# A change to a kernel

A Trainium2 kernel in raw Bass. Each change is traced through the code before it is run; then its result is given, and at the end why.

## The inputs

From the reference program:

~~~python
D_MODEL = 1024
BATCH = 1
SEQ = 256
DEPTH = 1
SB_HEADS = 8
SB_HEAD_DIM = 64
SB_WIDTH = SB_HEADS * SB_HEAD_DIM
SB_BLOCK = 128
POOL_WINDOWS = (2, 4, 8, 16)
POOL_GROUPS = 4
POOL_GROUP_DIM = 64
POOL_WIDTH = POOL_GROUPS * POOL_GROUP_DIM
GM_GROUPS = 4
GM_GROUP_DIM = 64
GM_WIDTH = GM_GROUPS * GM_GROUP_DIM
GM_CHUNK = 128
N_BRANCH = 3
D_FF = 4 * D_MODEL
RMS_EPS = 1e-6
IN_SIZES = (SB_WIDTH, SB_WIDTH, SB_WIDTH, POOL_WIDTH, GM_WIDTH, GM_WIDTH, N_BRANCH * D_MODEL)
D_IN = sum(IN_SIZES)
IN_SPLITS = tuple(int(s) for s in np.cumsum(IN_SIZES)[:-1])
DEPTH_2 = 2
N_MIXERS = 2
N_CONV_LAYERS = (DEPTH_2 + 1) // 2
N_ATTN_LAYERS = DEPTH_2 // 2
N_HEADS = 16
HEAD_DIM = D_MODEL // N_HEADS
MOBA_BLOCK = 256
MOBA_TOP_K = 3
Q_CHUNK = 64
CONV_WIDTH = 31
D_FF_2 = 4 * D_MODEL
N_MOD = 6
EPS = 1e-6
_drawn_inputs = setup_inputs
def setup_inputs(seed=0):
    out = dict(first_inputs(seed))
    for name, value in second_inputs(seed + 1).items():
        if name != "x":
            out[name + "_2"] = value
    return out
def setup_inputs(seed=0):
    import zlib
    import numpy as np
    out = dict(_drawn_inputs(seed))
    spreads = {}
    factors = {'gm_gain': 4.664,
     'b_spatial': 3.01,
     'mix_norm_g_2': 3.805,
     'conv_b_in_2': 8.0,
     'conv_dw_b_2': 8.0,
     'conv_ln_g_2': 4.692,
     'conv_ln_b_2': 8.0,
     'conv_b_out_2': 8.0,
     'attn_q_norm_g_2': 8.0,
     'attn_k_norm_g_2': 8.0}
    for name, (base, spread) in spreads.items():
        noise = np.random.default_rng([zlib.crc32(name.encode()), seed]).standard_normal(out[name].shape)
        drawn = base * np.exp(spread * noise) if base else spread * noise
        out[name] = __import__('jax').numpy.asarray(drawn.astype(out[name].dtype))
    for name, factor in factors.items():
        out[name] = (out[name] * factor).astype(out[name].dtype)
    return out
~~~

## The kernel

This version passes the check below. Parts that the changes do not touch are left out, as marked.

~~~python
from contextlib import ExitStack
import numpy as np
import concourse.bass as bass
from concourse import mybir
ALU = mybir.AluOpType
ACT = mybir.ActivationFunctionType
AX = mybir.AxisListType
F32 = mybir.dt.float32
F32R = mybir.dt.float32r
I32 = mybir.dt.int32
P = 128
SEQ = 256
TT = SEQ // P
D = 1024
# ... lines 15 to 21 left out
HD = 64
# ... lines 23 to 26 left out
SCALE = HD ** -0.5
# ... lines 28 to 32 left out
U_OUT = 25
U_MLP = (29, 73, 121)
U_CIN, U_COUT = 61, 69
U_QKV, U_WO = 105, 117
N_UNITS = 153
C_ID, C_ONE, C_TRI, C_M01, C_KEEP, C_NEG, C_DIST, C_END = 0, 128, 256, 384, 512, 640, 768, 1152
PARAMS = {}
# ... lines 40 to 48 left out
def shape_constants():
# ... lines 50 to 61 left out
    inv = np.zeros((P, 2, SEQ), np.float32)
# ... lines 63 to 66 left out
def build_kernel(nc, x, w_in, w_pool, pool_scale, gm_gain, w_spatial, b_spatial, w_br_sb, w_br_pool,
# ... lines 68 to 73 left out
    with ctx:
# ... lines 75 to 77 left out
        def place(name, shape, dt=F32):
            at = size[0]
            size[0] += (nbytes(shape) + 31) // 32 * 32
            return nc.alloc_sbuf_tensor_at(name, shape, dt, offset=at)
        def area(name, n):
            start = size[0]
            size[0] += n
            def at(tile, offset, shape):
# ... lines 86 to 91 left out
        X = place("X", [P, TT, D])
# ... lines 93 to 100 left out
        stat = place("stat", [P, 352])
        zero_r = place("zero_r", [P, P], F32R)
        qk_gain = place("qk_gain", [P, 2])
        ada_area = area("ada", 16384)
        row_area = area("rows", 12288)
        acc_area = area("acc", 2048)
        big = area("big", 33792)
        assert size[0] <= nc.sbuf_usable_end
        ada_raw = ada_area("ada_raw", 0, [P, 2, 4, 512])
        ada_acc = acc_area("ada_acc", 0, [P, 512])
# ... lines 111 to 117 stand in the diff
        sqr = big("sqr", 20480, [P, 4 * SEQ])
        lo_tmp = big("lo_tmp", 24576, [P, 2, SEQ])
        prow = big("prow", 16384, [P, 4, P])
        wsrow = big("wsrow", 18432, [P, 4, P])
        gate = big("gate", 0, [P, 6, TT, 512])
        qT = big("qT", 24576, [P, 4, SEQ])
        kT = big("kT", 28672, [P, 4, SEQ])
        gm_row = big("gm_row", 20480, [P, SEQ])
        vS = ada_area("vS", 0, [P, TT, 512])
# ... lines 127 to 140 stand in the diff
        csg = big("csg", 25536, [P, 2, 2, SEQ])
        cmr = big("cmr", 29632, [P, 2, SEQ])
        cmv = acc_area("cmv", 0, [P, 2, SEQ])
        Qs = big("Qs", 0, [P, TT, D])
        Ks = big("Ks", 8192, [P, TT, D])
# ... lines 146 to 150 left out
        ps = ctx.enter_context(nc.psum_tensor("ps", [P, 8, 512], F32))
        ident = cst[:, C_ID:C_ID + P]
        ones = cst[:, C_ONE:C_ONE + P]
# ... lines 154 to 158 left out
        def par(name, j=0, n=1):
            at = PARAMS[name][0] + j
            return pcol[:, at:at + n]
        def sem(name):
            return ctx.enter_context(nc.semaphore(name))
# ... lines 164 to 167 left out
        ada_landed = [sem(f"ada_landed{i}") for i in range(2)]
        ada_step = sem("ada_step")
        ada_cols = sem("ada_cols")
        ada_kept = sem("ada_kept")
# ... lines 172 to 174 left out
        misc_in = sem("misc_in")
# ... lines 176 to 184 left out
        par_ok = sem("par_ok")
        cond_sig = sem("cond_sig")
# ... lines 187 to 195 stand in the diff
        relu_done = sem("relu_done")
        sq_done = sem("sq_done")
# ... lines 198 to 221 left out
        o_lo = sem("o_lo")
# ... lines 223 to 269 left out
        def load(sp, n, src, j=None):
# ... lines 271 to 275 left out
        def rows3(w):
            return w.rearrange("(k p) n -> p k n", p=P)
        def unit_w(pe, u, j, act_h, act_l, k0, bank, first, nk=4):
# ... lines 279 to 282 left out
            for ct in range(UNIT // nk // P):
                o = ps[:, bank + ct // 2, (ct % 2) * SEQ:(ct % 2 + 1) * SEQ]
                c = slice(ct * P, (ct + 1) * P)
                for k in range(nk):
                    mm(pe, o, wh[:, k, c], act_h[:, k0 + k], first and k == 0 and ct % 2 == 0)
                    mm(pe, o, wh[:, k, c], act_l[:, k0 + k])
                    last = mm(pe, o, wl[:, k, c], act_h[:, k0 + k])
            last.then_inc(used, 1)
        def mm(pe, o, lhs, rhs, start=False):
            return nc.tensor.matmul(o, lhs, rhs, start=start, stop=False, skip_group_check=True)
        def unit_x(pe, u, j, act_h, act_l, k0, outs, first, nk=4, cols=512):
# ... lines 294 to 298 left out
            for tt in range(TT):
                t = slice(tt * P, (tt + 1) * P)
                for c in range(parts):
                    o = outs(tt, c)
                    n = slice(c * cols, (c + 1) * cols)
                    for k in range(nk):
                        mm(pe, o, act_h[:, k0 + k, t], wh[:, k, n], first and k == 0)
# ... lines 306 to 312 stand in the diff
                if f >= 2:
                    pe.wait_ge(hT_lo, 8 * b + 2 * (f - 2) + 2)
# ... lines 315 to 330 stand in the diff
                if scale is None:
                    nc.vector.tensor_tensor(hTl[:, k], tr_bank(k), hTh[:, k].bitcast(F32),
                                            ALU.subtract).then_inc(hT_lo, 1)
                elif bias is None:
                    nc.vector.scalar_tensor_tensor(out=hTl[:, k], in0=tr_bank(k), scalar=scale(k),
# ... lines 336 to 343 stand in the diff
        def link(dve, ins):
            links["dve"] += 1
            ins.then_inc(dve_chain, 1)
            dve.wait_ge(dve_chain, links["dve"])
# ... lines 348 to 355 left out
        def rsqrt(dve, y, ss, v, a, n):
            link(dve, nc.vector.tensor_scalar(v, ss, 1.0 / n, EPS, ALU.mult, ALU.add))
            link(dve, nc.vector.tensor_scalar(y.bitcast(I32), v.bitcast(I32), 1, None,
# ... lines 359 to 382 stand in the diff
                dve.wait_ge(x_ver, 2 * norm)
            link(dve, nc.vector.scalar_tensor_tensor(out=junk2[:], in0=X[:, 1], scalar=1.0, in1=X[:, 1],
# ... lines 385 to 398 stand in the diff
            return ps[:, 2 * tt:2 * tt + 2].rearrange("p b n -> p (b n)")
        y_tmp = (junk2, sqr)
        def post_act(act, which, done):
            act.wait_ge(used, done)
            for tt in range(TT):
                nc.scalar.activation((junk, junk2)[tt][:], y_full(tt), ACT.Square,
                                     accum_out=stat[:, tt:tt + 1]).then_inc(ss_post, 1)
# ... lines 406 to 413 left out
        def add_x(dve, tt, y):
            ins = nc.vector.tensor_tensor(X[:, tt], X[:, tt], y[:], ALU.add)
            ins.then_inc(x_ver, 1)
        def gated_dve(dve, done, row):
            dve.wait_ge(used, done)
            for tt in range(TT):
                link(dve, nc.vector.tensor_tensor(y_tmp[tt][:], y_full(tt), row[:], ALU.mult))
                add_x(dve, tt, y_tmp[tt])
        def hid(t, c):
# ... lines 423 to 429 stand in the diff
                                 skip_group_check=True)
            def first(c, u, j, chunk):
                pe.wait_ge(relu_done, chunk)
                unit_w(pe, u, j, hTh, hTl, 0, 4, True)
                unit_w(pe, u + 1, j + 1, hTh, hTl, 4, 4, False)
            def second(par_, u, j, chunk):
                pe.wait_ge(hid_lo, chunk)
# ... lines 437 to 463 stand in the diff
            second(1, n + 4, n + 4, 8 * m + 8)
        def mlp_act(act, m):
            u0 = U_MLP[m]
            def relu_of(chunk):
                nc.scalar.activation(relu[:], ps[:, 4:6].rearrange("p b n -> p (b n)"),
                                     ACT.Relu).then_inc(relu_done, 1)
            def hi_of(par_, chunk):
                act.wait_ge(sq_done, chunk + 1)
                nc.scalar.activation(hid(hidh, par_).rearrange("p k n -> p (k n)"), sqr[:],
                                     ACT.Copy).then_inc(hid_hi, 1)
# ... lines 474 to 489 left out
        def mlp_pool(pool, m):
            def square(chunk, free):
                pool.wait_ge(relu_done, chunk + 1)
                if free:
                    pool.wait_ge(hid_lo, chunk)
                nc.gpsimd.tensor_tensor(sqr[:], relu[:], relu[:], ALU.mult).then_inc(sq_done, 1)
# ... lines 496 to 505 stand in the diff
                else:
                    dve.wait_ge(ada_step, step)
                    ins = nc.vector.scalar_tensor_tensor(out=ada_acc[:], in0=w, scalar=s, in1=ada_acc[:],
# ... lines 509 to 516 stand in the diff
            def lo_of(par_, chunk):
                dve.wait_ge(hid_hi, chunk + 1)
# ... lines 519 to 521 left out
            dve_step(dve, u0)
            dve_step(dve, u0 + 1)
# ... lines 524 to 539 stand in the diff
            v1, v2 = rows3(w1), rows3(w2)
            def first(n, j, c, h):
# ... lines 542 to 554 stand in the diff
                second(u0 + 4 + h, u0 + 4 + h, 0, h)
            with nc.sync.Fori(0, 3, 1) as i:
                n, s = 8 * i + (u0 + 6), u0 + 6
# ... lines 558 to 565 stand in the diff
        conv_tap = sem("conv_tap")
        qsq = big("qsq", 24576, [P, TT, 512])
        def mod_shift(layer, vec, k):
            return modT[:, (layer * 6 + vec) * 8 + k:(layer * 6 + vec) * 8 + k + 1]
        def mod_scale(layer, vec, k):
# ... lines 571 to 577 left out
        def conv_out_part(dve, k):
            dve.wait_ge(cs_sig, k + 1)
            nc.vector.scalar_tensor_tensor(out=cxc[:, k], in0=cxc[:, k], scalar=par("conv_ln_b", k),
                                           in1=csg[:, k % 2, 0], op0=ALU.add, op1=ALU.mult).then_inc(cs_y, 1)
            dve.wait_ge(hT_hi, 32 + k + 1)
            nc.vector.tensor_tensor(hTl[:, k], cxc[:, k], hTh[:, k].bitcast(F32),
                                    ALU.subtract).then_inc(hT_lo, 1)
# ... lines 585 to 592 left out
        def _(sp):
            sp.dma_start(X[:], x.rearrange("a (t p) d -> p (a t) d", p=P)).then_inc(x_in, 16)
            sp.dma_start(cst[:], consts).then_inc(cst_in, 16)
            win = rows3(w_in[0])
# ... lines 597 to 602 stand in the diff
                    n = 2304 + 512 * c
                    load(sp, U_GATE + 2 * c + h, win[:, 4 * h:4 * h + 4, n:n + 512])
            for c in range(2):
                load(sp, U_BR + c, rows3(w_br_sb[0])[:, :, 512 * c:512 * c + 512])
            load(sp, U_BR + 2, rows3(w_br_pool[0]))
            load(sp, U_BR + 3, rows3(w_br_gm[0]))
            def square(first, w):
                for c in range(2):
# ... lines 611 to 616 stand in the diff
                    load(sp, U_CIN + 2 * c + h,
                         rows3(conv_w_in_2[0])[:, :, D * h + SEQ * c:D * h + SEQ * c + SEQ])
            square(U_COUT, conv_w_out_2[0])
            mlp_sp(sp, 1, mlp_w1_2[0], mlp_w2_2[0])
# ... lines 621 to 626 left out
            for tt in range(TT):
                sp.wait_ge(x_ver, 2 * 5 + tt + 1)
                sp.dma_start(out[0, tt * P:(tt + 1) * P, :], X[:, tt]).then_inc(out_sem, 16)
            sp.wait_ge(out_sem, 32)
        @block.tensor
        def _(pe):
            pe.wait_ge(par_in, 16 * N_PAR_DMAS)
            pe.wait_ge(cst_in, 16)
            for g, (at, n) in enumerate(((0, N_MISC), (128, 96), (256, 124), (380, 124))):
                nc.tensor.transpose(ps[:, 0, at:at + n], prow[0:n, g], ident[0:n, 0:n])
            for g in range(4):
# ... lines 638 to 649 stand in the diff
            pe.wait_ge(kT_kept, 1)
            unit_x(pe, U_GV, None, hTh, hTl, 0, lambda tt, c: ps[:, 2, tt * SEQ:(tt + 1) * SEQ],
                   True, nk=8, cols=SEQ)
# ... lines 653 to 671 left out
            def values(h):
# ... lines 673 to 676 left out
                r, at = slice(HD * (h % 2), HD * (h % 2) + HD), (h // 2 % 2) * SEQ
# ... lines 678 to 680 left out
            for s in range(12):
# ... lines 682 to 698 left out
                if s == 9:
# ... lines 700 to 702 left out
                    for i in range(2):
                        last = mm(pe, ps[:, 5, i * SEQ:(i + 1) * SEQ], wpd[:, i], pp[:, i, 16:16 + SEQ], True)
                    last.then_inc(mix_done, 1)
                    pe.wait_ge(vn_ok, 1)
                    for g4 in range(4):
                        r = slice(HD * (g4 % 2), HD * (g4 % 2) + HD)
                        for tt in range(TT):
                            at = (g4 // 2) * SEQ + tt * P
                            last = mm(pe, ps[r, 6, at:at + P], gv[:, tt, g4 * HD:(g4 + 1) * HD],
                                      wsT[:, g4], True)
                    last.then_inc(mix_done, 1)
            pe.wait_ge(gate_kept, 6)
            pe.wait_ge(o_lo, 6)
            for c in range(2):
                unit_x(pe, U_BR + c, None, hidh, hidl, 0, lambda tt, _, c=c: ps[:, 2 * c + tt], True)
            pe.wait_ge(o_lo, 8)
            unit_x(pe, U_BR + 2, None, hidh, hidl, 4, lambda tt, c: ps[:, 4 + 2 * c + tt], True, nk=2)
            pe.wait_ge(br_done, 2)
# ... lines 721 to 735 stand in the diff
                    if i or layer:
# ... lines 737 to 743 stand in the diff
                                                modT[:, m:m + 1].broadcast_to([P, P]), ident,
                                                start=True, stop=True)
                    last.then_inc(row_bc, 1)
            gate_rows(0)
            norm_pe(pe, 2, 3, 3)
            pe.wait_ge(hT_lo, 32)
# ... lines 750 to 756 left out
            for k in range(KT):
                last = mm(pe, ps[:, 4, 0:SEQ], ones, cacc[:, k], k == 0)
            last.then_inc(cs_sum, 1)
            pe.wait_ge(cs_sq, 1)
            for k in range(KT):
                last = mm(pe, ps[:, 5, 0:SEQ], ones, cacc[:, k], k == 0)
# ... lines 763 to 769 stand in the diff
            pe.wait_ge(hT_lo, 56)
            def qkv(c):
# ... lines 772 to 776 left out
            def qk_transposes(src, first):
                pe.wait_ge(qk_n, 1 + first // 4)
                for f in range(4):
                    if first + f >= 2:
                        pe.wait_ge(qk_T, first + f - 1)
                    for k in (2 * f, 2 * f + 1):
                        for tt in range(TT):
                            at = (k % 2) * SEQ + tt * P
                            last = nc.tensor.transpose(ps[:, 6 + f % 2, at:at + P],
                                                       src[:, tt, k * P:(k + 1) * P], ident)
                    last.then_inc(qk_tr, 1)
# ... lines 788 to 794 left out
            for s in range(AT_HEADS + 3):
# ... lines 796 to 804 left out
                if 2 <= s < AT_HEADS + 2:
# ... lines 806 to 812 left out
                    for i in range(3):
                        last = nc.tensor.transpose(ps[:, b, i * P:(i + 1) * P], p[:, i * P:(i + 1) * P], ident)
                    last.then_inc(s_tr, 1)
                if s >= 3:
                    h = s - 3
                    pe.wait_ge(s_pT, h + 1)
                    if h >= 4:
                        pe.wait_ge(hT_lo, 56 + h // 2 - 1)
# ... lines 821 to 829 stand in the diff
            for name, src in PAR_SRC:
                at, n = PARAMS[name]
                if name == "conv_dw":
                    v = src.rearrange("a t (k p) -> (a t k) p", p=P)
                    for g in range(2):
                        act.dma_start(prow[0:124, 2 + g], v[124 * g:124 * g + 124]).then_inc(par_in, 16)
                else:
                    v = src.rearrange("a (k p) -> (a k) p", p=P)
                    act.dma_start(prow[at % P:at % P + n, at // P], v).then_inc(par_in, 16)
            act.dma_start(wsrow[:], w_spatial[0].rearrange("g t p -> t g p")).then_inc(par_in, 16)
            act.dma_start(inv[:], inv_count).then_inc(misc_in, 16)
# ... lines 841 to 845 left out
            for g in range(4):
                r = slice(HD * (g % 2), HD * (g % 2) + HD)
                act.dma_start(wpd[r, g // 2, r], w_pool[0, g]).then_inc(misc_in, 16)
# ... lines 849 to 856 left out
            norm_act(act, 0, 0, 0, None, lambda k: par("g_mix_pre", k), lambda k: 0.0)
            nc.scalar.activation(cond[:, 8:16], par("c", 0, 8), ACT.Sigmoid).then_inc(cond_sig, 1)
            act_step(act, 0)
            act_step(act, 1)
            nc.scalar.activation(qT[:].rearrange("p k n -> p (k n)"),
# ... lines 862 to 867 stand in the diff
            def gelu_parts(i, x):
                nc.scalar.activation(gt[:, 0], x, ACT.Square).then_inc(gelu_act, 1)
                act.wait_ge(gelu_dve, 2 * i + 1)
                nc.scalar.activation(gt[:, 1], gt[:, 0], ACT.Sigmoid, scale=GELU_2C).then_inc(gelu_act, 1)
            act.wait_ge(pad_ok, 1)
            nc.scalar.activation(pp[:, :, 16:16 + SEQ], ps[:, 0].rearrange("p (k n) -> p k n", k=2),
                                 ACT.Copy).then_inc(p_kept, 1)
# ... lines 875 to 879 left out
            def softplus(h):
# ... lines 881 to 886 left out
                nc.scalar.activation(t, ps[:, 4 + h % 2, 0:384], ACT.Abs, scale=SCALE).then_inc(abs_done, 1)
# ... lines 888 to 912 left out
            for k in range(2):
                nc.scalar.activation(hidh[:, 4 + k], ps[:, 5, k * SEQ:(k + 1) * SEQ], ACT.Copy,
                                     scale=par("pool_scale", k)).then_inc(o_hi, 1)
# ... lines 916 to 928 left out
            def keep_rows(layer):
                for i, dst in enumerate((row_a, row_b)):
                    act.wait_ge(row_bc, 2 * layer + i + 1)
                    if i:
                        act.wait_ge(x_ver, 4 if layer == 0 else 8)
                    nc.scalar.activation(dst[:], pair(4).rearrange("p b n -> p (b n)"),
                                         ACT.Copy).then_inc(row_kept, 1)
# ... lines 936 to 942 stand in the diff
                for h in range(2):
                    act_step(act, U_CIN + 2 * c + h)
                for i in range(2):
                    if c >= 2:
                        act.wait_ge(u_ok, 2 * (c - 2) + i + 1)
                    nc.scalar.activation(csg[:, c % 2, i], ps[:, chunk_bank(c) + 1, i * SEQ:(i + 1) * SEQ],
                                         ACT.Sigmoid, bias=par("conv_b_in", 8 + 2 * c + i)).then_inc(glu_sig, 1)
# ... lines 950 to 953 left out
            for k in range(KT):
                act.wait_ge(cs_ln, k + 1)
                nc.scalar.activation(csg[:, k % 2, 0], cxc[:, k], ACT.Sigmoid,
                                     bias=par("conv_ln_b", k)).then_inc(cs_sig, 1)
                act.wait_ge(cs_y, k + 1)
                nc.scalar.activation(hTh[:, k], cxc[:, k], ACT.Copy).then_inc(hT_hi, 1)
# ... lines 960 to 975 left out
            def keep_T(dst, i, first):
                for f in range(4):
                    act.wait_ge(qk_tr, first + f + 1)
                    nc.scalar.activation(dst[:, 2 * f:2 * f + 2].rearrange("p k n -> p (k n)"),
                                         ps[:, 6 + f % 2], ACT.Copy,
                                         scale=qk_gain[:, i:i + 1]).then_inc(qk_T, 1)
# ... lines 982 to 988 left out
            for s in range(AT_HEADS + 4):
                if 1 <= s < AT_HEADS + 1:
                    h = s - 1
                    act.wait_ge(s_max, h + 1)
                    for i, c in enumerate((slice(0, P), slice(P, 384))):
                        m = 320 + 2 * (h % 2) + i
                        last = nc.scalar.activation(aS[:, h % 3, c], aS[:, h % 3, c], ACT.Exp, scale=SCALE,
                                                    bias=stat[:, m:m + 1], accum_out=stat[:, m + 8:m + 9])
# ... lines 997 to 1003 left out
                if s >= 4 and s % 2 == 0 and s < AT_HEADS + 4:
                    k = (s - 4) // 2
                    act.wait_ge(s_o, 2 * k + 2)
                    nc.scalar.activation(hTh[:, k], ps[:, k % 2, 0:SEQ], ACT.Copy).then_inc(hT_hi, 1)
# ... lines 1008 to 1012 left out
        def _(dve):
            nc.vector.sem_inc(ada_step, 8)
            nc.vector.sem_inc(ada_kept, 1)
# ... lines 1016 to 1019 left out
            for g in range(4):
                link(dve, nc.vector.tensor_tensor(wsT[:, g], ps[:, 1, g * P:(g + 1) * P], keep, ALU.mult))
            dve_inc(par_ok)
            norm_dve(dve, 0, 0, 0, lambda k: par("g_mix_pre", k), None)
            for n in range(RING):
                split_lo(dve, n, n)
# ... lines 1026 to 1035 stand in the diff
                dve.wait_ge(gelu_act, 2 * i + 1)
                link(dve, nc.vector.tensor_scalar(gt[:, 0], gt[:, 0], GELU_A, 1.0, ALU.mult, ALU.add))
                nc.vector.tensor_tensor(gt[:, 0], gt[:, 0], x, ALU.mult).then_inc(gelu_dve, 1)
# ... lines 1039 to 1055 left out
            src, total = pp, gt[:, 2].rearrange("p (k n) -> p k n", k=2)
            for g, w in enumerate(WINDOWS):
                dst, at = (pa, pb)[g % 2], w - 1
# ... lines 1059 to 1063 left out
                src = dst
# ... lines 1065 to 1112 left out
            for k in range(2):
                dve.wait_ge(o_hi, 8)
                nc.vector.scalar_tensor_tensor(out=hidl[:, 4 + k], in0=ps[:, 5, k * SEQ:(k + 1) * SEQ],
                                               scalar=par("pool_scale", k), in1=hidh[:, 4 + k].bitcast(F32),
                                               op0=ALU.mult, op1=ALU.subtract).then_inc(o_lo, 1)
# ... lines 1118 to 1123 left out
            for b in (1, 2):
# ... lines 1125 to 1127 left out
                for c in range(2):
                    g = gate[:, 2 * b + c]
                    link(dve, nc.vector.tensor_tensor(g, g, pair((4, 0)[b - 1] + 2 * c), ALU.mult))
                    ins = nc.vector.tensor_tensor(gate[:, c], gate[:, c], g, ALU.add)
                    if b == 1:
                        link(dve, ins)
                    else:
# ... lines 1135 to 1141 stand in the diff
            mlp_dve(dve, 0)
            dve.wait_ge(row_b_in, 16)
            post_dve(dve, 1, row_b)
            def mod_norm(norm, fill, b, layer, vec):
                sc = (layer * 6 + vec + 1) * 8
                g = par("mix_g" if vec == 0 else "mlp_g", 8 * layer, 8)
                link(dve, nc.vector.scalar_tensor_tensor(out=modT[:, sc:sc + 8], in0=modT[:, sc:sc + 8],
# ... lines 1149 to 1155 stand in the diff
            for c in range(4):
                for h in range(2):
                    dve_step(dve, U_CIN + 2 * c + h)
                for i in range(2):
                    dve.wait_ge(glu_sig, 2 * c + i + 1)
                    ins = nc.vector.scalar_tensor_tensor(
# ... lines 1162 to 1165 left out
                for t in range(TAPS):
                    for i in range(2):
                        k = 2 * c + i
                        w = par("conv_dw", t * KT + k)
                        src = u_pad[:, k, t:t + SEQ]
# ... lines 1171 to 1173 left out
                        else:
                            dve.wait_ge(conv_tap, 62 * c + 2 * t - 1 + i)
                            ins = nc.vector.scalar_tensor_tensor(out=cacc[:, k], in0=src, scalar=w,
# ... lines 1177 to 1225 left out
            for s in range(AT_HEADS + 4):
                if s < AT_HEADS:
# ... lines 1228 to 1235 left out
                    ins = nc.vector.scalar_tensor_tensor(out=a, in0=dist, scalar=slope,
# ... lines 1237 to 1254 left out
                if s >= 4 and s % 2 == 0:
                    k = (s - 4) // 2
                    dve.wait_ge(hT_hi, 56 + k + 1)
                    nc.vector.tensor_tensor(hTl[:, k], ps[:, k % 2, 0:SEQ], hTh[:, k].bitcast(F32),
                                            ALU.subtract).then_inc(hT_lo, 1)
# ... lines 1260 to 1266 left out
        def _(pool):
# ... lines 1268 to 1271 left out
            pool.wait_ge(o_lo, 8)
            pool.dma_start(row_a[:], row(g_mix_post[0])).then_inc(row_a_in, 16)
            pool.dma_start(row_b[:], row(g_ff_post[0])).then_inc(row_b_in, 16)
            pool.dma_start(row_c[:], row(conv_b_out_2[0])).then_inc(row_c_in, 16)
# ... lines 1276 to 1283 stand in the diff
            nc.gpsimd.sem_inc(pool_x, 1)
            mlp_pool(pool, 1)
# ... lines 1286 to 1307 left out
~~~

## The check

Each version is built for the chip and then run in the instruction-level simulator with its race detector on. The run must end, and the outputs must be finite and agree with the reference within bounds. A version can fail by a data race, a semaphore race, a deadlock, NaN or inf, wrong values, a read of memory that it has not written, or a refusal by the build. The simulator fills memory that was never written with NaN and refuses most reads of bytes that still belong to an earlier tile.

## Change 1, to the kernel above

~~~diff
--- before.py
+++ after.py
@@ -111,7 +111,7 @@
         row_a = row_area("row_a", 0, [P, D])
         row_b = row_area("row_b", 4096, [P, D])
         row_c = row_area("row_c", 8192, [P, D])
-        xn = big("xn", 0, [P, TT, D])
+        diag_n = big("diag_n", 0, [P, TT, P])
         junk = big("junk", 8192, [P, D])
         junk2 = big("junk2", 12288, [P, D])
         relu = big("relu", 16384, [P, 4 * SEQ])
@@ -127,14 +127,14 @@
         sbt = ada_area("sbt", 4096, [P, 2, 3, 384])
         gt = ada_area("gt", 4096, [P, 3, 512])
         gv = ada_area("gv", 13312, [P, TT, SEQ])
-        wpd = ada_area("wpd", 15360, [P, 2, P])
+        wpd = big("wpd", 21504, [P, 2, P])
         wsT = row_area("wsT", 0, [P, 4, P])
         pp = row_area("pp", 2048, [P, 2, 16 + SEQ])
         pa = row_area("pa", 4224, [P, 2, 16 + SEQ])
         pb = row_area("pb", 6400, [P, 2, 16 + SEQ])
         gu = row_area("gu", 8576, [P, 2, SEQ])
         bsp = row_area("bsp", 10624, [P, 2, P])
-        inv = acc_area("inv", 0, [P, 2, SEQ])
+        inv = big("inv", 22528, [P, 2, SEQ])
         u_pad = big("u_pad", 0, [P, KT, PAD + SEQ])
         cacc = big("cacc", 9152, [P, KT, SEQ])
         cxc = big("cxc", 17344, [P, KT, SEQ])
@@ -187,9 +187,8 @@
         mod_ok = sem("mod_ok")
         x_ver = sem("x_ver")
         ss_act = sem("ss_act")
-        rstd_ok = sem("rstd_ok")
-        xn_act = sem("xn_act")
-        xn_dve = sem("xn_dve")
+        diag_ok = sem("diag_ok")
+        hT_full = sem("hT_full")
         tr_done = sem("tr_done")
         hT_hi = sem("hT_hi")
         hT_lo = sem("hT_lo")
@@ -306,7 +305,7 @@
                         mm(pe, o, act_l[:, k0 + k, t], wh[:, k, n])
                         last = mm(pe, o, act_h[:, k0 + k, t], wl[:, k, n])
             last.then_inc(used, 1)
-        def transposes(pe, fill, b, src, ready):
+        def transposes(pe, fill, b, src, ready, diag=None):
             for wait, value in ready:
                 pe.wait_ge(wait, value)
             for f in range(4):
@@ -315,16 +314,25 @@
                 for k in (2 * f, 2 * f + 1):
                     for tt in range(TT):
                         at = (k % 2) * SEQ + tt * P
-                        last = nc.tensor.transpose(ps[:, 6 + f % 2, at:at + P], src(tt, k), ident)
+                        o = ps[:, 6 + f % 2, at:at + P]
+                        if diag is None:
+                            last = nc.tensor.transpose(o, src(tt, k), ident)
+                        else:
+                            last = nc.tensor.matmul(o, src(tt, k), diag[:, tt], start=True, stop=True)
                 last.then_inc(tr_done, 1)
         def tr_bank(k):
             return ps[:, 6 + (k // 2) % 2, (k % 2) * SEQ:(k % 2 + 1) * SEQ]
-        def hT_act(act, fill, b, scale, bias):
+        def hT_act(act, fill, b, scale, bias, mod=None):
             for k in range(KT):
                 act.wait_ge(tr_done, 4 * fill + k // 2 + 1)
+                if mod is not None and k % 2:
+                    if k > 1:
+                        act.wait_ge(hT_lo, 8 * b + k - 1)
+                    nc.scalar.activation(lo_tmp[:, 1], tr_bank(k), ACT.Identity, bias=bias(k),
+                                         scale=scale(k)).then_inc(hT_full, 1)
                 nc.scalar.activation(hTh[:, k], tr_bank(k), ACT.Identity, bias=bias(k),
                                      scale=scale(k)).then_inc(hT_hi, 1)
-        def hT_dve(dve, fill, b, scale, bias):
+        def hT_dve(dve, fill, b, scale, bias, mod=None):
             for k in range(KT):
                 if k % 2 == 0:
                     dve.wait_ge(hT_hi, 8 * b + k + 2)
@@ -336,8 +344,11 @@
                                                    in1=hTh[:, k].bitcast(F32), op0=ALU.mult,
                                                    op1=ALU.subtract).then_inc(hT_lo, 1)
                 else:
-                    link(dve, nc.vector.tensor_scalar(lo_tmp[:, k % 2], tr_bank(k), scale(k), bias(k),
-                                                      ALU.mult, ALU.add))
+                    if k % 2:
+                        dve.wait_ge(hT_full, 4 * mod + k // 2 + 1)
+                    else:
+                        link(dve, nc.vector.tensor_scalar(lo_tmp[:, 0], tr_bank(k), scale(k), bias(k),
+                                                          ALU.mult, ALU.add))
                     nc.vector.tensor_tensor(hTl[:, k], lo_tmp[:, k % 2], hTh[:, k].bitcast(F32),
                                             ALU.subtract).then_inc(hT_lo, 1)
         links = {"dve": 0, "act": 0, "pool": 0}
@@ -359,24 +370,23 @@
                                               ALU.logical_shift_right))
             link(dve, nc.vector.tensor_scalar(y.bitcast(I32), y.bitcast(I32), -1.0, RSQRT_MAGIC,
                                               ALU.mult, ALU.add))
+            link(dve, nc.vector.tensor_scalar(v, v, -0.5, None, ALU.mult))
             for _ in range(3):
                 link(dve, nc.vector.tensor_tensor(a, y, y, ALU.mult))
                 link(dve, nc.vector.tensor_tensor(a, a, v, ALU.mult))
-                link(dve, nc.vector.tensor_scalar(a, a, -0.5, 1.5, ALU.mult, ALU.add))
-                link(dve, nc.vector.tensor_tensor(y, y, a, ALU.mult))
+                link(dve, nc.vector.scalar_tensor_tensor(out=y, in0=a, scalar=1.5, in1=y, op0=ALU.add,
+                                                         op1=ALU.mult))
         N_SS, N_Y, N_A, N_V = stat[:, 0:2], stat[:, 8:10], stat[:, 16:18], stat[:, 24:26]
-        def norm_act(act, norm, fill, b, free, scale, bias):
+        def norm_act(act, norm, fill, b, free, scale, bias, mod=None):
             if norm == 0:
                 act.wait_ge(x_in, 16)
             else:
                 act.wait_ge(x_ver, 2 * norm)
             nc.scalar.activation(junk[:], X[:, 0], ACT.Square, accum_out=stat[:, 0:1]).then_inc(ss_act, 1)
-            act.wait_ge(rstd_ok, norm + 1)
-            nc.scalar.activation(xn[:, 0], X[:, 0], ACT.Copy, scale=stat[:, 8:9]).then_inc(xn_act, 1)
             if free:
                 act.wait_ge(used, free)
-            hT_act(act, fill, b, scale, bias)
-        def norm_dve(dve, norm, fill, b, scale, bias):
+            hT_act(act, fill, b, scale, bias, mod)
+        def norm_dve(dve, norm, fill, b, scale, bias, mod=None):
             if norm == 0:
                 dve.wait_ge(x_in, 16)
             else:
@@ -385,14 +395,15 @@
                                                      op0=ALU.mult, op1=ALU.mult, accum_out=stat[:, 1:2]))
             dve.wait_ge(ss_act, norm + 1)
             rsqrt(dve, N_Y, N_SS, N_V, N_A, D)
-            dve_inc(rstd_ok)
-            nc.vector.tensor_scalar(xn[:, 1], X[:, 1], stat[:, 9:10], None, ALU.mult).then_inc(xn_dve, 1)
-            hT_dve(dve, fill, b, scale, bias)
+            for tt in range(TT):
+                nc.vector.tensor_scalar(diag_n[:, tt], ident, stat[:, 8 + tt:9 + tt], None,
+                                        ALU.mult).then_inc(diag_ok, 1)
+            hT_dve(dve, fill, b, scale, bias, mod)
         def dve_inc(s, n=1):
             nc.vector.sem_inc(s, n)
         def norm_pe(pe, norm, fill, b):
-            transposes(pe, fill, b, lambda tt, k: xn[:, tt, k * P:(k + 1) * P],
-                       [(xn_act, norm + 1), (xn_dve, norm + 1)])
+            transposes(pe, fill, b, lambda tt, k: X[:, tt, k * P:(k + 1) * P],
+                       [(diag_ok, 2 * norm + 2)], diag_n)
         def y_bank(tt, c):
             return ps[:, 2 * tt + c]
         def y_full(tt):
@@ -423,7 +434,9 @@
             return t[:, 4 * (c % 2):4 * (c % 2) + 4]
         def mlp_pe(pe, m):
             u0 = U_MLP[m]
+            pe.wait_ge(hT_lo, 8 * (2, 5, 8)[m] + 4)
             unit_w(pe, u0, None, hTh, hTl, 0, 4, True)
+            pe.wait_ge(hT_lo, 8 * (2, 5, 8)[m] + 8)
             unit_w(pe, u0 + 1, None, hTh, hTl, 4, 4, False)
             for b in range(4):
                 nc.tensor.matmul(ps[:, b, 0:2], zero_r[:], zero_r[:, 0:2], start=True, stop=False,
@@ -437,27 +450,18 @@
                 for h in range(2):
                     unit_x(pe, u + h, j + h, hid(hidh, par_), hid(hidl, par_), 0,
                            lambda tt, c, h=h: y_bank(tt, h), False)
-            def cols(chunk):
-                pe.wait_ge(ada_step, chunk * 8 + 16)
-                pe.wait_ge(ada_kept, chunk + 1)
-                for q in range(4):
-                    last = nc.tensor.matmul(ps[:, 6, q:q + 1], ada_acc[:, q * P:(q + 1) * P],
-                                            ones[:, 0:1], start=True, stop=True)
-                last.then_inc(ada_cols, 1)
             with nc.tensor.Fori(0, 3, 1) as i:
                 n, s = 8 * i + (u0 + 2), u0 + 2
                 first(1, n, s, 2 * i + (8 * m + 1))
                 if m < 2:
-                    cols(4 * i + 12 * m)
+                    ada_sum(pe, ada_loop(m, i)[0][0])
                 second(0, n + 2, s + 2, 2 * i + (8 * m + 1))
                 if m < 2:
-                    cols(4 * i + (12 * m + 1))
+                    ada_sum(pe, ada_loop(m, i)[1][0])
                 first(2, n + 4, s + 4, 2 * i + (8 * m + 2))
                 if m < 2:
-                    cols(4 * i + (12 * m + 2))
+                    ada_sum(pe, ada_loop(m, i)[2][0])
                 second(1, n + 6, s + 6, 2 * i + (8 * m + 2))
-                if m < 2:
-                    cols(4 * i + (12 * m + 3))
             n = u0 + 26
             first(7, n, n, 8 * m + 7)
             second(0, n + 2, n + 2, 8 * m + 7)
@@ -496,10 +500,28 @@
             square(8 * m, m > 0)
             with nc.gpsimd.Fori(1, 8, 1) as c:
                 square(c + 8 * m, True)
-        def ada_unit(dve, layer, chunk, h):
-            dve.wait_ge(ada_landed[h], chunk * 16 + 16)
+        ADA_EARLY = [(c, 0, c) for c in range(4)]
+        ADA_OUT = [(c, 0, c) for c in (4, 5)]
+        def ada_loop(m, i):
+            if m == 0:
+                return [(3 * i + 6, 0, 2 * i + 6), (3 * i + 7, 0, 2 * i + 7), (3 * i + 8, 1, i)]
+            return [(3 * i + (15 + q), 1, 3 * i + (3 + q)) for q in range(3)]
+        def ada_load(sp, chunk, h):
+            number, layer, c = chunk
+            sp.wait_ge(ada_step, number * 8 + (4 * h + 4))
+            src = rows3(ada_w_2[layer])[:, 4 * h:4 * h + 4, bass.ds(c * 512, 512)]
+            sp.dma_start(ada_raw[:, h], src).then_inc(ada_landed[h], 16)
+        def ada_sum(pe, number):
+            pe.wait_ge(ada_step, number * 8 + 16)
+            pe.wait_ge(ada_kept, number + 1)
+            for q in range(4):
+                last = nc.tensor.matmul(ps[:, 6, q:q + 1], ada_acc[:, q * P:(q + 1) * P],
+                                        ones[:, 0:1], start=True, stop=True)
+            last.then_inc(ada_cols, 1)
+        def ada_unit(dve, number, h):
+            dve.wait_ge(ada_landed[h], number * 16 + 16)
             for k in range(4):
-                step = chunk * 8 + (8 + 4 * h + k)
+                step = number * 8 + (8 + 4 * h + k)
                 w, s = ada_raw[:, h, k], cond[:, 4 * h + k:4 * h + k + 1]
                 if h == 0 and k == 0:
                     ins = nc.vector.tensor_scalar(ada_acc[:], w, s, None, ALU.mult)
@@ -509,8 +531,9 @@
                                                          op0=ALU.mult, op1=ALU.add)
                 ins.then_inc(ada_step, 1)
         def ada_keep(dve, chunk):
-            dve.wait_ge(ada_cols, chunk + 1)
-            at = bass.ds(chunk * 4, 4)
+            number, layer, c = chunk
+            dve.wait_ge(ada_cols, number + 1)
+            at = bass.ds(c * 4 + 48 * layer, 4)
             nc.vector.tensor_tensor(modT[:, at], ps[:, 6, 0:4], ada_bT[:, at], ALU.add).then_inc(ada_kept, 1)
         def mlp_dve(dve, m):
             u0 = U_MLP[m]
@@ -524,16 +547,16 @@
             lo_of(0, 8 * m)
             def body(u, s, js, chunk, ada):
                 for j in js:
-                    if ada is not None:
-                        ada_unit(dve, m, ada + j // 2, j % 2)
+                    if ada is not None and j < 6:
+                        ada_unit(dve, ada[j // 2][0], j % 2)
                     dve_step(dve, u + j, j=s + j)
                     if j % 4 == 1 and j < len(js) - 1:
                         lo_of(1 - j // 4, chunk + j // 4)
-                    if ada is not None and j % 2:
-                        ada_keep(dve, ada + j // 2)
+                    if ada is not None and j < 6 and j % 2:
+                        ada_keep(dve, ada[j // 2])
             with nc.vector.Fori(0, 3, 1) as i:
                 body(8 * i + (u0 + 2), u0 + 2, range(8), 2 * i + (8 * m + 1),
-                     4 * i + 12 * m if m < 2 else None)
+                     ada_loop(m, i) if m < 2 else None)
             body(u0 + 26, u0 + 26, range(6) if m < 2 else range(3), 8 * m + 7, None)
         def mlp_sp(sp, m, w1, w2):
             u0 = U_MLP[m]
@@ -542,13 +565,10 @@
                 load(sp, n, v1[:, 4 * h:4 * h + 4, bass.ds(c * 512, 512)], j)
             def second(n, j, c, h):
                 load(sp, n, v2[:, bass.ds(c * 4, 4), h * 512:h * 512 + 512], j)
-            def ada(i, j):
-                chunk, h = 4 * i + j // 2, j % 2
-                sp.wait_ge(ada_step, (chunk + 12 * m) * 8 + (4 * h + 4))
-                src = rows3(ada_w_2[m])[:, 4 * h:4 * h + 4, bass.ds(chunk * 512, 512)]
-                sp.dma_start(ada_raw[:, h], src).then_inc(ada_landed[h], 16)
             for h in range(2):
                 first(u0 + h, u0 + h, 0, h)
+                if m == 0:
+                    ada_load(sp, ADA_OUT[1], h)
             for h in range(2):
                 first(u0 + 2 + h, u0 + 2 + h, 1, h)
             for h in range(2):
@@ -558,8 +578,8 @@
                 for j in range(8):
                     c = 2 * i + (2, 1, 3, 2)[j // 2]
                     (first, second)[j // 2 % 2](n + j, s + j, c, j % 2)
-                    if m < 2:
-                        ada(i, j)
+                    if m < 2 and j < 6:
+                        ada_load(sp, ada_loop(m, i)[j // 2], j % 2)
             for h in range(2):
                 second(u0 + 30 + h, u0 + 30 + h, 7, h)
         ada_bT = par("ada_b", 0, 96)
@@ -597,6 +617,9 @@
             for c in range(4):
                 for h in range(2):
                     load(sp, 2 * c + h, win[:, 4 * h:4 * h + 4, 512 * c:512 * c + 512])
+                    if 2 <= 2 * c + h < 6:
+                        for half in range(2):
+                            ada_load(sp, ADA_EARLY[2 * c + h - 2], half)
             load(sp, U_GV, win[:, :, 2048:2304])
             for c in range(6):
                 for h in range(2):
@@ -611,6 +634,9 @@
                     for h in range(2):
                         load(sp, first + 2 * c + h, rows3(w)[:, 4 * h:4 * h + 4, 512 * c:512 * c + 512])
             square(U_OUT, w_out[0])
+            sp.wait_ge(o_lo, 8)
+            for half in range(2):
+                ada_load(sp, ADA_OUT[0], half)
             mlp_sp(sp, 0, w_ff_in[0], w_ff_out[0])
             for c in range(4):
                 for h in range(2):
@@ -638,12 +664,20 @@
                 last = nc.tensor.transpose(ps[:, 1, g * P:(g + 1) * P], wsrow[:, g], ident)
             last.then_inc(par_tr, 1)
             norm_pe(pe, 0, 0, 0)
-            pe.wait_ge(hT_lo, 8)
             for c, bank in ((0, 0), (1, 2)):
+                if c == 0:
+                    pe.wait_ge(hT_lo, 4)
                 unit_w(pe, 2 * c, None, hTh, hTl, 0, bank, True)
+                if c == 0:
+                    pe.wait_ge(hT_lo, 8)
+                if c:
+                    ada_sum(pe, 0)
                 unit_w(pe, 2 * c + 1, None, hTh, hTl, 4, bank, False)
+                if c:
+                    ada_sum(pe, 1)
             for h in range(2):
                 unit_x(pe, U_V + h, None, hTh, hTl, 4 * h, lambda tt, c: ps[:, 4 + tt], h == 0)
+                ada_sum(pe, 2 + h)
             pe.wait_ge(qkv_kept, 1)
             unit_w(pe, U_PU, None, hTh, hTl, 0, 0, True)
             unit_w(pe, U_PU + 1, None, hTh, hTl, 4, 0, False)
@@ -721,15 +755,17 @@
             unit_x(pe, U_BR + 3, None, hidh, hidl, 6, lambda tt, c: ps[:, 2 * c + tt], True, nk=2)
             transposes(pe, 1, 1, lambda tt, k: gate[:, k // 4, tt, (k % 4) * P:(k % 4 + 1) * P],
                        [(merged, 2)])
-            def square(first, b):
-                pe.wait_ge(hT_lo, 8 * b + 8)
+            def square(first, b, whole=False, ada=()):
                 for c in range(2):
                     for h in range(2):
+                        if c == 0:
+                            pe.wait_ge(hT_lo, 8 * b + (8 if whole else 4 * h + 4))
                         unit_x(pe, first + 2 * c + h, None, hTh, hTl, 4 * h,
                                lambda tt, _, c=c: y_bank(tt, c), h == 0)
-            square(U_OUT, 1)
+                    if ada:
+                        ada_sum(pe, ada[c][0])
+            square(U_OUT, 1, ada=ADA_OUT)
             norm_pe(pe, 1, 2, 2)
-            pe.wait_ge(hT_lo, 24)
             mlp_pe(pe, 0)
             def gate_rows(layer):
                 for i, vec in enumerate((2, 5)):
@@ -737,7 +773,7 @@
                         pe.wait_ge(row_kept, 2 * layer + i)
                     else:
                         pe.wait_ge(relu_done, 8)
-                    pe.wait_ge(ada_kept, 12 * layer + 13)
+                    pe.wait_ge(ada_kept, (16, 25)[layer])
                     for k in range(KT):
                         m = layer * 48 + vec * 8 + k
                         last = nc.tensor.matmul(ps[:, 4 + k // 4, (k % 4) * P:(k % 4 + 1) * P],
@@ -763,7 +799,6 @@
             last.then_inc(cs_sum, 1)
             square(U_COUT, 4)
             norm_pe(pe, 3, 4, 5)
-            pe.wait_ge(hT_lo, 48)
             mlp_pe(pe, 1)
             gate_rows(1)
             norm_pe(pe, 4, 5, 6)
@@ -821,9 +856,8 @@
                     r, b, v = slice(HD * (h % 2), HD * (h % 2) + HD), h // 2 % 2, slice(h * HD, h * HD + HD)
                     mm(pe, ps[r, b, 0:SEQ], Vs[:, 0, v], aT[:, h % 3, 0:SEQ], True)
                     mm(pe, ps[r, b, P:SEQ], Vs[:, 1, v], aT[:, h % 3, SEQ:384]).then_inc(s_o, 1)
-            square(U_WO, 7)
+            square(U_WO, 7, True)
             norm_pe(pe, 5, 6, 8)
-            pe.wait_ge(hT_lo, 72)
             mlp_pe(pe, 2)
         @block.scalar
         def _(act):
@@ -862,6 +896,7 @@
                                  pair(0).rearrange("p b n -> p (b n)"), ACT.Copy).then_inc(qkv_kept, 1)
             for u in range(2, 6):
                 act_step(act, u)
+            act.wait_ge(ada_step, 8 + 8 * 4)
             nc.scalar.activation(vS[:], pair(4), ACT.Copy).then_inc(qkv_kept, 1)
             act_step(act, 6)
             act_step(act, 7)
@@ -936,7 +971,7 @@
             def mod_norm(norm, fill, b, free, layer, vec):
                 act.wait_ge(mod_ok, norm - 1)
                 norm_act(act, norm, fill, b, free, lambda k: mod_scale(layer, vec, k),
-                         lambda k: mod_shift(layer, vec, k))
+                         lambda k: mod_shift(layer, vec, k), mod=norm - 2)
             keep_rows(0)
             mod_norm(2, 3, 3, U_CIN, 0, 0)
             for c in range(4):
@@ -1026,10 +1061,16 @@
             dve.wait_ge(cond_sig, 1)
             link(dve, nc.vector.tensor_tensor(cond[:, 0:8], cond[:, 8:16], par("c", 0, 8), ALU.mult))
             for u in range(4):
+                for half in range(2):
+                    ada_unit(dve, u, half)
                 dve_step(dve, u)
+                if u == 3:
+                    break
+                ada_keep(dve, ADA_EARLY[u])
             dve.wait_ge(used, 4)
             nc.vector.tensor_copy(kT[:].rearrange("p k n -> p (k n)"),
                                   pair(2).rearrange("p b n -> p (b n)")).then_inc(kT_kept, 1)
+            ada_keep(dve, ADA_EARLY[3])
             for u in range(4, 8):
                 dve_step(dve, u)
             def gelu(i, x, dst):
@@ -1135,7 +1176,11 @@
                         ins.then_inc(merged, 1)
             hT_dve(dve, 1, 1, None, None)
             for u in range(U_OUT, U_OUT + 4):
+                chunk = ADA_OUT[(u - U_OUT) // 2]
+                ada_unit(dve, chunk[0], (u - U_OUT) % 2)
                 dve_step(dve, u)
+                if (u - U_OUT) % 2:
+                    ada_keep(dve, chunk)
             dve.wait_ge(row_a_in, 16)
             post_dve(dve, 0, row_a)
             norm_dve(dve, 1, 2, 2, lambda k: par("g_ff_pre", k), None)
@@ -1149,7 +1194,7 @@
                                                          scalar=1.0, in1=g, op0=ALU.add, op1=ALU.mult))
                 dve_inc(mod_ok)
                 norm_dve(dve, norm, fill, b, lambda k: mod_scale(layer, vec, k),
-                         lambda k: mod_shift(layer, vec, k))
+                         lambda k: mod_shift(layer, vec, k), mod=norm - 2)
             mod_norm(2, 3, 3, 0, 0)
             dve.wait_ge(tr_done, 16)
             link(dve, nc.vector.memset(u_pad[:, :, 0:PAD], 0.0))
@@ -1276,8 +1321,7 @@
             mlp_pool(pool, 0)
             pool.wait_ge(row_kept, 1)
             pool.wait_ge(row_c_in, 16)
-            pool.wait_ge(xn_act, 3)
-            pool.wait_ge(xn_dve, 3)
+            pool.wait_ge(tr_done, 16)
             link_pool(pool, nc.gpsimd.tensor_tensor(row_c[:], row_c[:], row_a[:], ALU.mult))
             for tt in range(TT):
                 link_pool(pool, nc.gpsimd.tensor_tensor(X[:, tt], X[:, tt], row_c[:], ALU.add))
~~~

### Trace

1. Hunks in order.
- `xn` becomes `diag_n` (big 0..1024).
- `wpd` moves to big 21504..22528 and `inv` to big 22528..24576.
- `rstd_ok`, `xn_act`, `xn_dve` give way to `diag_ok`, `hT_full`.
- `transposes` gains a matmul against `diag`, banks 6/7.
- `hT_act`/`hT_dve` move the odd-k affine to ACT, through `lo_tmp[:, 1]`.
- `rsqrt` scales `v` by -0.5 and fuses two operations.
- `norm_*` drop the xn writes and add two diag writes.
- `mlp_pe` takes over the `hT_lo` waits; ada chunks are renumbered: four early, two during U_OUT, nine in each of MLP 0 and 1.
- SP, PE, ACT, DVE call sites follow; `gate_rows` waits 16 and 25; Pool waits `tr_done` 16.

2. Normalised transpose. `nc.tensor.matmul(o, src(tt, k), diag[:, tt], start=True, stop=True)` has X[t, d] as lhsT and diag(r) as rhs, giving X[t,d]·r[t] at [d, t], the old transposed xn. Shapes are 128x128 fp32, SBUF in and PSUM out. Each `start` clears bits in the bank but no data, and nothing accumulates over these columns, so the sibling column blocks survive. `diag_ok` rises by 2 per norm, so `2 * norm + 2` is exact: 2, 4, ..., 12. Is the rstd settled? The last write of y is a `link`, so DVE waited for it.

3. Does anyone overwrite X while PE now reads it? At norm 2 Pool adds `row_c` into X. It waits `tr_done` 16; norm 2 is fill 3, whose last increment is 4·3+4 = 16. ACT's Square precedes via `ss_act`, DVE's square via `link`, both ahead of `diag_ok`. Other `add_x` writes come after `used` of later units. The `u_pad` memset over `diag_n` also follows `dve.wait_ge(tr_done, 16)`.

4. Other overlays of `diag_n`. gate[0] is read by fill 1; DVE's `hT_dve(dve, 1, 1, ...)` waits for its last `hT_hi` before norm 1 writes diag. u_pad is consumed before norm 3 and Qs before norm 5, both upstream of the residual add that the norm waits on.

5. rsqrt algebra. y is seeded from the bits of v before v changes; then a = y²·(-v/2) and y = (a + 1.5)·y, Newton's step. Correct for three trips.

6. Odd-k handshake, base 8b. ACT k=1: full, then hi. DVE k=0 waits `hT_hi` 8b+2; k=1 waits `hT_full` 4·mod+1. ACT k=3 waits `hT_lo` 8b+2, so DVE has finished k=1 and `lo_tmp[:, 1]` is free. DVE k=2 waits hi 8b+4, which ACT reaches. Last: ACT k=7 waits 8b+6, DVE k=7 waits full 4·mod+4. No cycle. mod = 0..3 for norms 2..5, four increments each. A PSUM clash? DVE reads bank of pair k only after both hi copies, and the full read precedes the odd hi on ACT; PE refills that bank after `hT_lo`. Closed.

7. First use of `lo_tmp[:, 1]` (25600..26624) by ACT overlaps csg and qsq. Norms 3 and 5 begin with ACT waiting `x_ver`, which follows DVE's conv and attention work. Ordered.

8. Moved `wpd`/`inv`: the big range 21504..24576 lies in gate[5] (20480..24576) and in sqr. junk ends at 12288, junk2 at 16384, wsrow at 20480, lo_tmp starts at 24576, so no printed early tenant conflicts. Does gate[5] arrive too soon? Its writer is left out. gm_row already lay in gate[5], and PE uses `wpd` at `s == 9`, just ahead of the `vn_ok` wait and the matmuls there; `inv` feeds `pp`, read by those same wpd matmuls. Twelve gate units match twelve trips, which would place gate[5]'s last unit at s=11; the printed lines show no conflict. sqr is much later.

9. Early ada: `ada_step` starts at 8. Chunk n half h waits 8n+4h+4. Chunk 0: 4, 8, met. Chunk 1: 12, 16, after `ada_unit(0)`. Could DVE's `for n in range(RING): split_lo` need a unit behind chunk 1's wait? RING's line is left out. In the passing MLP loop, SP loads u0+6 at j=0 with an ada load after each unit, while DVE's first loop step is u0+2: a ring of 8 would need u0+10 behind a load waiting for `ada_unit` half 1, which would hang there. With slots repeating every 8 units, RING is at most 4, so units 0..3 precede chunk 1's wait. Closed.

10. Trips. u=0: ada_unit(0); step 0 needs unit 4, which follows chunk 1's waits (12, 16), met. `ada_keep(0)` needs `ada_cols` 1; PE gives it after unit 2. u=1: step 1 needs unit 5 behind waits 20, 24, met by ada_unit(1); keep follows unit 3. u=2: unit 6 behind 28, 32; keep needs ada_sum(2) after unit 4, split at step 0. u=3: no keep until after kT; ada_sum(3) follows unit 5. No cycle. Bank 6 was drained by `hT_lo` 8.

11. ada_raw lies under vS, sbt, gt, gv. ACT waits `8 + 8 * 4` = 40, all four chunks read, before vS; gt is used later. Chunk 4's load waits `o_lo` 8, after every attention, pool and gate-mix product. `ada_acc` no longer shares with `inv`.

12. ADA_OUT: SP waits 36, 40, loads; unit 29; waits 44 (ada_unit(4,0)); unit 30; waits 48. DVE step 25 needs unit 29, step 26 unit 30: available in that order. ada_sum(4) and (5) follow each c; fill 2's bank-6 writes wait `diag_ok`, behind ada_keep(5).

13. Loops. MLP 0, i=0: numbers 6, 7, 8; first wait 52, count reaching 56. i=1: first wait 76 against 80. i=2: 12, 13, 14. Layer 0 covers c 6..11, layer 1 c 0..2. MLP 1: numbers 15..23, c 3..11; first wait 124 against 128. The sums sit after first, second, first, as DVE keeps at j=1, 3, 5. kept is 16 then 25, matching `gate_rows`. modT offsets c·4+48·layer cover 0..95.

14. Earlier starts on `hT_lo`: 8b+4 then 8b+8 match the four-k units; b is 2, 5, 8 in mlp_pe. U_OUT and U_COUT write banks 0..3, whose readers finished before `merged` or the conv sums; U_WO keeps the full wait since its sources sit in banks 0 and 1.

15. Forecast. No fault was found. The riskiest accesses are gate[5] over `wpd`/`inv`, resting on PE's `vn_ok` and s=9 order with the gate writer unseen, and ada_raw under vS, closed by `act.wait_ge(ada_step, 8 + 8 * 4)` . The version should pass.

Verdict before the run: it passes the check (chance of passing: 83 in 100).

### Result

The version passed the check.

## Why change 1 passed

A near version failed with a data race:

~~~text
RaceCondition: Single-core race (core 0)
WRITE(ada_acc_65) without proper synchronization with prior op WRITE(inv_92) that updates misc_in to 16, but this WRITE only waited on misc_in >= 0. The prior op is SDMA packets on HWDGE queue of Activation (qActDynamicHW) engines 0,1,2,3,4,5,6,7,8,9,10,11,12,13,14,15 (#14 on engine 0).
Prior Instruction I-5093 : ACT DMACopy out=[dt.float32@inv_92_set:[[512, 128], [1, 512]]] in=[dt.float32@in_inv_count_set:[[512, 128], [1, 512]]] queue=qActDynamicHW mode=Copy oob_is_err=True cce_op=AluOpType.bypass single_packet=False ant_dge_precooked=True  update:S[misc_in]+=16
[cut]
~~~

From that version to this one:

~~~diff
--- before.py
+++ after.py
@@ -135,5 +135,5 @@
         gu = row_area("gu", 8576, [P, 2, SEQ])
         bsp = row_area("bsp", 10624, [P, 2, P])
-        inv = acc_area("inv", 0, [P, 2, SEQ])
+        inv = big("inv", 22528, [P, 2, SEQ])
         u_pad = big("u_pad", 0, [P, KT, PAD + SEQ])
         cacc = big("cacc", 9152, [P, KT, SEQ])
@@ -568,4 +568,6 @@
             for h in range(2):
                 first(u0 + h, u0 + h, 0, h)
+                if m == 0:
+                    ada_load(sp, ADA_OUT[1], h)
             for h in range(2):
                 first(u0 + 2 + h, u0 + 2 + h, 1, h)
@@ -628,13 +630,12 @@
             load(sp, U_BR + 2, rows3(w_br_pool[0]))
             load(sp, U_BR + 3, rows3(w_br_gm[0]))
-            def square(first, w, ada=()):
+            def square(first, w):
                 for c in range(2):
                     for h in range(2):
                         load(sp, first + 2 * c + h, rows3(w)[:, 4 * h:4 * h + 4, 512 * c:512 * c + 512])
-                for chunk in ada:
-                    for half in range(2):
-                        ada_load(sp, chunk, half)
+            square(U_OUT, w_out[0])
             sp.wait_ge(o_lo, 8)
-            square(U_OUT, w_out[0], ADA_OUT)
+            for half in range(2):
+                ada_load(sp, ADA_OUT[0], half)
             mlp_sp(sp, 0, w_ff_in[0], w_ff_out[0])
             for c in range(4):
~~~

The easiest place to break was the accumulator's bytes. The change starts the conditioning chunks early, so DVE runs `ada_unit(dve, u, half)` for units 0 to 3 near the start. Its first `nc.vector.tensor_scalar(ada_acc[:], w, s, None, ALU.mult)` follows waits on `cond_sig` and `ada_landed`, and no printed line makes it wait for `misc_in`.

In the near version `inv` was still `acc_area("inv", 0, [P, 2, SEQ])`, the same 2048 bytes as `ada_acc`. The message names exactly that: a write of `ada_acc_65` against the DMA I-5093 into `inv_92`, with `misc_in >= 0` as all that it waited for on that DMA's semaphore. The writing instruction is cut from the message; it is likely that `tensor_scalar`.

`inv = big("inv", 22528, [P, 2, SEQ])` removes the overlap. The kernel before the change held both in that area, but its first chunk came only in MLP 0, far later than the pooling that uses `inv`; the exact wait stands in left-out lines.

The deciding rule, from the message and the code: a write onto bytes that an earlier DMA fills must be ordered after that DMA's completion. The DMA page agrees: only the full 16 means that all data landed. A chip run of either version is not run.

The trace in hindsight. The forecast was right. Step 11 closes the near version's fault in one clause, "`ada_acc` no longer shares with `inv`", but does not say that the early `ada_unit` would otherwise race the DMA; step 15 ranks other accesses as riskier. The counts recompute: waits 36, 40, 44, 48 for chunks 4 and 5, 52 against 56 and 124 against 128 in the loops, kept 16 and 25. Steps 8, 9 and 10 lean on left-out lines: the writer of gate[5], the readers of `inv`, the value of `RING` and the body of `dve_step`. The pass settles the doubt over gate[5] and the early load order for the simulator only.

To carry over. When work is moved to an earlier point in a kernel with hand-placed buffers, list every tenant of its scratch bytes at the new time, DMA destinations included, and find the wait on each DMA's full count or a move that ends the overlap.
